# A change to a kernel

A Trainium2 kernel in raw Bass. Each change is traced through the code before it is run; then its result is given, and at the end why.

## The inputs

From the reference program:

~~~python
D_MODEL = 2048
BATCH = 1
SEQ = 256
DEPTH = 1
DEC_BATCH = 1
DEC_SEQ = 256
PAST_LEN = 128
RET_HEADS = 8
RET_DK = 128
RET_DV = 128
RET_QK = RET_HEADS * RET_DK
RET_WIDTH = RET_HEADS * RET_DV
CHUNK = 128
DIFF_HEADS = 8
DIFF_DQK = 64
DIFF_DV = 128
DIFF_QK = DIFF_HEADS * 2 * DIFF_DQK
DIFF_WIDTH = DIFF_HEADS * DIFF_DV
Q_BLOCK = 128
MIX_WIDTH = RET_WIDTH + DIFF_WIDTH
P_IN = 2 * RET_QK + 2 * RET_WIDTH + 2 * DIFF_QK + DIFF_WIDTH
PEER_HEADS = 8
PEER_NKEYS = 128
PEER_N = PEER_NKEYS * PEER_NKEYS
PEER_QDIM = 256
PEER_TOPK = 16
TOKEN_BLOCK = 128
EPS = 1e-6
kernel_name = "hybrid_retention_diffattn_peer_encoder"
_drawn_inputs = setup_inputs
def setup_inputs(seed: int = 0) -> dict:
    key = jax.random.key(seed)
    ks = jax.random.split(key, 32)
    f32 = jnp.float32
    nrm = lambda k, shape, s: jax.random.normal(k, shape, f32) * s
    base_logit = jnp.log(2.0 ** (5.0 + jnp.arange(RET_HEADS, dtype=f32)) - 1.0)
    return {
        "x_prompt": nrm(ks[0], (BATCH, SEQ, D_MODEL), 1.0),
        "x_sample": nrm(ks[1], (DEC_BATCH, DEC_SEQ, D_MODEL), 1.0),
        "c_prompt": nrm(ks[2], (BATCH, D_MODEL), 1.0),
        "c_sample": nrm(ks[3], (DEC_BATCH, D_MODEL), 1.0),
        "ada_w": nrm(ks[4], (DEPTH, D_MODEL, 6 * D_MODEL), 0.5 * D_MODEL ** -0.5),
        "ada_b": nrm(ks[5], (DEPTH, 6 * D_MODEL), 0.02),
        "mix_pre_w": 1.0 + nrm(ks[6], (DEPTH, D_MODEL), 0.02),
        "mix_post_w": 1.0 + nrm(ks[7], (DEPTH, D_MODEL), 0.02),
        "ffn_pre_w": 1.0 + nrm(ks[8], (DEPTH, D_MODEL), 0.02),
        "ffn_post_w": 1.0 + nrm(ks[9], (DEPTH, D_MODEL), 0.02),
        "w_in": nrm(ks[10], (DEPTH, D_MODEL, P_IN), D_MODEL ** -0.5),
        "w_out": nrm(ks[11], (DEPTH, MIX_WIDTH, D_MODEL), MIX_WIDTH ** -0.5),
        "ret_decay_fwd": base_logit[None] + nrm(ks[12], (DEPTH, RET_HEADS), 0.1),
        "ret_decay_bwd": base_logit[None] + nrm(ks[13], (DEPTH, RET_HEADS), 0.1),
        "ret_gn_w": 1.0 + nrm(ks[14], (DEPTH, RET_WIDTH), 0.02),
        "diff_lambda_q1": nrm(ks[15], (DEPTH, DIFF_DQK), 0.1),
        "diff_lambda_k1": nrm(ks[16], (DEPTH, DIFF_DQK), 0.1),
        "diff_lambda_q2": nrm(ks[17], (DEPTH, DIFF_DQK), 0.1),
        "diff_lambda_k2": nrm(ks[18], (DEPTH, DIFF_DQK), 0.1),
        "diff_subln_w": 1.0 + nrm(ks[19], (DEPTH, DIFF_DV), 0.02),
        "peer_w_query": nrm(ks[20], (DEPTH, D_MODEL, PEER_HEADS * PEER_QDIM), D_MODEL ** -0.5),
        "peer_sub_keys": nrm(ks[21], (DEPTH, PEER_HEADS, 2, PEER_NKEYS, PEER_QDIM // 2), (PEER_QDIM // 2) ** -0.5),
        "peer_u": nrm(ks[22], (DEPTH, PEER_N, D_MODEL), D_MODEL ** -0.5),
        "peer_v": nrm(ks[23], (DEPTH, PEER_N, D_MODEL), D_MODEL ** -0.5),
    }
def setup_inputs(seed=0):
    import zlib
    import numpy as np
    out = dict(_drawn_inputs(seed))
    spreads = {}
    factors = {'ffn_post_w': 8.0, 'ret_gn_w': 2.908}
    for name, (base, spread) in spreads.items():
        noise = np.random.default_rng([zlib.crc32(name.encode()), seed]).standard_normal(out[name].shape)
        drawn = base * np.exp(spread * noise) if base else spread * noise
        out[name] = __import__('jax').numpy.asarray(drawn.astype(out[name].dtype))
    for name, factor in factors.items():
        out[name] = (out[name] * factor).astype(out[name].dtype)
    return out
~~~

## The kernel

This version passes the check below. Parts that the changes do not touch are left out, as marked.

~~~python
import math
import numpy as np
P = 128
D = 2048
KD = D // P
SEQ = 256
GROUPS = 2
TPG = SEQ // P
NT = GROUPS * TPG
T = NT * P
HEADS = 8
DQK = 64
MODS = 6
NB = 512
ADA_BLOCKS = MODS * D // NB
EPS = 1e-6
LAM_INIT = 0.8 - 0.6 * math.exp(-0.3 * 0)
PEER_HEADS = 8
# ... lines 19 to 35 stand in the diff
        def sbuf(name, shape, dtype=f32):
# ... lines 37 to 47 stand in the diff
        x_sb = big_x[:, :].rearrange("p (t d) -> p t d", t=NT)
        h_t = big_h[:, :].rearrange("p (k t) -> p k t", k=KD)
        o_sb = big_h[:, :].rearrange("p (t d) -> p t d", t=NT)
        mix_t = big_m[:, :].rearrange("p (k t) -> p k t", k=KD)
        slab_t = big_w[:, 0:8192].rearrange("p (k c) -> p k c", k=KD)
        slab_v = big_w[:, 8192:14336].rearrange("p (k c) -> p k c", k=KD)
        def carver(arena):
            at = [0]
            def take(n):
                at[0] += n
                assert at[0] <= arena.shape[1], at[0]
                return arena[:, at[0] - n:at[0]]
            return take
        take = carver(small)
# ... lines 62 to 65 left out
        dist = take(2 * 384).rearrange("p (s u) -> p s u", s=2)
        decay_log = take(384)
        decay_tab = take(384)
        ret_p = take(GROUPS * 512).rearrange("p (g s t) -> p g s t", g=GROUPS, s=TPG)
        soft = take(4 * 512).rearrange("p (u m k) -> p u m k", u=4, m=2)
        attn = take(4 * SEQ).rearrange("p (u k) -> p u k", u=4)
# ... lines 72 to 84 stand in the diff
        bias_rows = small[0:GROUPS, 3 * NB:6 * NB].rearrange("g (r n) -> g r n", r=3)
        ada_ring = [big_w[:, 0:8192], big_m[:, :], big_h[:, :]]
        ada_ring = [a.rearrange("p (k n) -> p k n", k=KD) for a in ada_ring]
        wo_ring = [big_w[:, i * KD * WOC:(i + 1) * KD * WOC].rearrange("p (k n) -> p k n", k=KD) for i in range(2)]
        post1_sb, pre2_sb = (big_w[:, i * D:(i + 1) * D] for i in (0, 1))
# ... lines 90 to 99 stand in the diff
        nt_a, nt_b, nt_y = take(8), take(8), take(8)
        silu_c = take(2 * KD)
        silu_e = take(2 * KD)
# ... lines 103 to 106 left out
        lam = take(2)
        bn6 = take(NT * 6).rearrange("p (t s) -> p t s", t=NT)
        mv = take(NT * 2).rearrange("p (t s) -> p t s", t=NT)
# ... lines 110 to 129 stand in the diff
        best_v = take(NT * TOPK).rearrange("p (t k) -> p t k", t=NT)
        best_p = take(NT * TOPK).bitcast(u32).rearrange("p (t k) -> p t k", t=NT)
        part_u = take(NT * TOPK).bitcast(u32)
# ... lines 133 to 138 stand in the diff
        names = """consts rows_in x_in cols_in sumsq silu_e silu colsT cols_ev a1_cols lg_e lam_e lg_rdy
            ada_in0 ada_in1 ada_in2 ada_mm ada_row mod_out0 mod_out1 mod_out2 xs xtr xtr_act xtr_dve
            w_t_in w_v_in alibi_in proj proj_ev gate
# ... lines 142 to 148 stand in the diff
        def wait(eng, name, value):
            if not isinstance(value, int) or value > 0:
                eng.wait_ge(S[name], value)
        def wait_alone(eng, name, value):
            wait(eng, name, value)
            eng.sem_inc(S["spare"], 1)
        PRE1, GN, SUB = 4 * KD, 5 * KD, 5 * KD + HEADS
        MOD_ROWS = 2 * 2 * KD
        def groups_of(unit):
            return unit // TPG, unit % TPG
        @block.sync
# ... lines 160 to 166 stand in the diff
            def ada_load(n, r):
                sp.dma_start(ada_ring[r], ada_w[ds(n, 1)].rearrange("a p k n -> p (a k) n")).then_inc(S[f"ada_in{r}"], 16)
                sp.dma_start(bias_rows[:, r, :], ada_b[:, ds(n * NB, NB)].partition_broadcast(GROUPS)).then_inc(S[f"ada_in{r}"], 16)
            def mod_store(n, r):
                sp.wait_ge(S["ada_row"], n + 1)
                sp.dma_start(mod_d[:, ds(n * NB, NB)], mod_rows[:, r, :]).then_inc(S[f"mod_out{r}"], 16)
            for r in range(3):
                ada_load(r, r)
            for t in range(NT):
                sp.dma_start(x_sb[:, t, :], x[t * P:(t + 1) * P, :]).then_inc(S["x_in"], 16)
# ... lines 177 to 184 left out
            for g in range(GROUPS):
                sp.dma_start(cols_in[g * 2 * KD:(g + 1) * 2 * KD, :],
                             mod_d[g, 0:2 * D].rearrange("(r c) -> r c", c=P)).then_inc(S["cols_in"], 16)
            def slab_loads(h):
                wait(sp, "proj", 8 * (h - 1) + 4)
                sp.dma_start(slab_t, w_t[ds(h, 1)].rearrange("a p k n -> p (a k) n")).then_inc(S["w_t_in"], 16)
# ... lines 191 to 205 left out
            sp.dma_start(alibi, alibi_c[HEADS - 1]).then_inc(S["alibi_in"], 16)
            def wo_load(n, r):
                sp.dma_start(wo_ring[r], w_o[ds(n, 1)].rearrange("a p k n -> p (a k) n")).then_inc(S[f"wo_in{r}"], 16)
# ... lines 209 to 211 left out
            def coef_load(g):
                for dst, v in ((gate1_sb, 2), (shift2_sb, 3), (scale2_sb, 4)):
                    sp.dma_start(dst, mod_d[g:g + 1, v * D:(v + 1) * D].partition_broadcast(P)).then_inc(S["coef_in"], 16)
# ... lines 215 to 219 left out
            sp.wait_ge(S["wo_mm"], D // WOC * NT)
            sp.dma_start(post1_sb, post1.partition_broadcast(P)).then_inc(S["coef_in"], 16)
            sp.dma_start(pre2_sb, pre2.partition_broadcast(P)).then_inc(S["coef_in"], 16)
# ... lines 223 to 227 left out
            sp.dma_start(wq_ring[1], w_q[1]).then_inc(S["wq_in1"], 16)
            with sp.Fori(1, PEER_HEADS // 2) as i:
# ... lines 230 to 243 stand in the diff
            def ada_block(i, r):
                n = i * 3 + r
# ... lines 246 to 257 left out
            pe.wait_ge(S["consts"], 48)
            pe.wait_ge(S["cols_in"], 48)
            n_rows = MOD_ROWS + KD + HEADS + 1
            nc.tensor.transpose(bank(3)[:, 0:n_rows], cols_in[0:n_rows, :], ident[0:n_rows, 0:n_rows]).then_inc(S["colsT"], 1)
# ... lines 262 to 333 left out
            def out_transposes(a, w):
# ... lines 335 to 339 left out
                src = diff_o if w else ret_o
# ... lines 341 to 398 left out
            def route_head(i, r):
                hd = i * 2 + r
                wait(pe, f"wq_in{r}", 16 * (i + 1))
                for m in range(2):
                    wait(pe, "q_ev", 2 * (hd - 1) + m + 1)
                    for k in range(KD):
                        last = mm(bank(m), wq_ring[r][:, k, m * P:(m + 1) * P], h2_t[:, k, :], start=k == 0, stop=k == KD - 1)
                    last.then_inc(S["q_mm"], 1)
                for m in range(2):
                    wait(pe, "q_ev", 2 * hd + m + 1)
                    wait(pe, "sc_dve", 2 * (hd - 2) + m + 1)
# ... lines 410 to 415 left out
            for r in range(2):
                route_head(0, r)
# ... lines 418 to 423 stand in the diff
            act.wait_ge(S["consts"], 16 * 3)
            acti(silu_e, silu_c, ACT.Exp, scale=-1.0).then_inc(S["silu_e"], 1)
            act.wait_ge(S["lg_e"], 1)
            acti(lg_t[0], lg_t[0], ACT.Exp, scale=-1.0).then_inc(S["lg_e"], 1)
            act.wait_ge(S["lam_e"], 1)
            acti(lam_dot[:, 0:2], lam_dot[:, 0:2], ACT.Exp).then_inc(S["lam_e"], 1)
            for t in range(NT):
                act.wait_ge(S["x_in"], 16 * NT)
                wait(act, "sumsq", t)
                acti(psum[:, 4 * NB:8 * NB], x_sb[:, t, :], ACT.Square, accum_out=ss_x[:, t:t + 1]).then_inc(S["sumsq"], 1)
            act.wait_ge(S["colsT"], 1)
            acti(cols[:, 0:SUB + 1], bank(3)[:, 0:SUB + 1], ACT.Copy).then_inc(S["cols_ev"], 1)
            act.wait_ge(S["a1_cols"], 1)
            for k in range(0, KD, 2):
                act.wait_ge(S["xtr"], k + 1)
                for g in range(GROUPS):
                    last = acti(h_t[:, k, g * SEQ:(g + 1) * SEQ], bank(4 + k % 4)[:, g * SEQ:(g + 1) * SEQ], ACT.Identity,
                                scale=cols[:, (2 * g + 1) * KD + k:(2 * g + 1) * KD + k + 1],
                                bias=cols[:, 2 * g * KD + k:2 * g * KD + k + 1])
                last.then_inc(S["xtr_act"], 1)
            def decay_exp(a):
                act.wait_ge(S["dlog"], a + 1)
                wait(act, "ret_pd", 2 * a)
                acti(decay_tab, decay_log, ACT.Exp).then_inc(S["dtab"], 1)
            def evacuate(h, n):
                wait(act, "proj", 8 * h + n + 1)
                if n < 4:
                    wait(act, "ret_s" if n < 2 else "dif_s", 2 * h if n < 2 else 4 * h)
                    dst = (k_t, q_t, dk_t, dq_t)[n]
# ... lines 453 to 462 left out
            def soft_exp(a, u):
                wait(act, "dif_m", 4 * a + u // TPG * TPG + 2)
                for m in range(2):
                    last = acti(soft[:, u, m, :], soft[:, u, m, :], ACT.Exp, scale=DQK ** -0.5, bias=nmax[:, u, m:m + 1],
                                accum_out=esum[:, u, m:m + 1])
# ... lines 468 to 477 left out
            def out_evacuate(a, w):
                wait_alone(act, "out_t", 2 * a + w + 1)
                scale = sub_w if w else cols[:, ds(GN + a, 1)]
# ... lines 481 to 519 left out
            junk = psum[:, 4 * NB:8 * NB]
            for t in range(NT):
                wait(act, "o_sq", t)
                acti(junk, o_sb[:, t, :], ACT.Square, accum_out=ss_x[:, t:t + 1]).then_inc(S["o_sq"], 1)
# ... lines 524 to 529 left out
            for t in range(NT):
                act.wait_ge(S["x1"], t + 1)
                wait(act, "x1_sq", t)
                acti(junk, x_sb[:, t, :], ACT.Square, accum_out=ss_x[:, 4 + t:5 + t]).then_inc(S["x1_sq"], 1)
# ... lines 534 to 536 left out
            def query_evacuate(i):
                for r in range(2):
                    for m in range(2):
                        hd = i * 2 + r
                        wait(act, "q_mm", 2 * hd + m + 1)
                        wait(act, "sc_mm", 2 * (hd - 1) + m + 1)
                        acti(qt_sb[:, m, :], bank(m), ACT.Copy).then_inc(S["q_ev"], 1)
            query_evacuate(0)
            with act.Fori(1, PEER_HEADS // 2) as i:
# ... lines 546 to 562 stand in the diff
            chain = [0]
            def link(ins):
                chain[0] += 1
                ins.then_inc(S["dve"], 1)
                dve.wait_ge(S["dve"], chain[0])
            class Chain:
                def __init__(self, before, turn, per_turn):
                    self.base, self.n, self.per_turn = turn * per_turn + before, 0, per_turn
                def __call__(self, ins, alone=False):
                    self.n += 1
                    ins.then_inc(S["dve"], 1)
                    (wait_alone if alone else wait)(dve, "dve", self.base + self.n)
                def done(self):
                    assert self.n == self.per_turn, self.n
            def rsqrt(link, out_, v, y, a):
                link(vec.tensor_scalar(a.bitcast(i32), v.bitcast(i32), 1, None, ALU.logical_shift_right))
                link(vec.tensor_scalar(y.bitcast(i32), a.bitcast(i32), -1.0, float(RSQRT_MAGIC), ALU.mult, ALU.add))
                for n in range(4):
                    link(vec.scalar_tensor_tensor(a, y, -0.5, y, ALU.mult, ALU.mult))
                    link(vec.tensor_tensor(a, a, v, ALU.mult))
                    link(vec.scalar_tensor_tensor(out_ if n == 3 else y, a, 1.5, y, ALU.add, ALU.mult))
            RSQRT = 14
# ... lines 585 to 604 left out
            for n in range(2):
                last = vec.tensor_tensor_reduce(out=lam_in[:, 2 * n, :], in0=lam_in[:, 2 * n, :], in1=lam_in[:, 2 * n + 1, :],
                                                scale=1.0, scalar=0.0, op0=ALU.mult, op1=ALU.add, accum_out=lam_dot[:, n:n + 1])
# ... lines 608 to 774 left out
            def route_head(i, r, link):
                hd = i * 2 + r
                for m in range(2):
                    b = bank(2 + m + 4 * r)
                    wait_alone(dve, "sc_mm", 2 * hd + m + 1)
                    top16(lambda t: b[:, t * P:(t + 1) * P], lambda t: masked[:, t, 0:NKEYS], top_v[:, m], top_i[:, m], link)\
                        .then_inc(S["sc_dve"], 1)
                wait(dve, "sc_dve", 2 * hd + 2)
# ... lines 783 to 787 left out
                hot = onehot.rearrange("p (t k i) -> p t k i", t=NT, k=TOPK)
                for m in range(2):
                    op, by = (ALU.bitwise_and, TOPK - 1) if m else (ALU.logical_shift_right, 4)
                    link(vec.tensor_scalar(part_u, best_p.rearrange("p t k -> p (t k)"), by, None, op))
                    link(vec.tensor_copy(part_f, part_u))
                    link(vec.tensor_tensor(hot, part_f.rearrange("p (t k) -> p t k", t=NT).unsqueeze(3).to_broadcast(pairs),
# ... lines 794 to 802 stand in the diff
            with dve.Fori(0, PEER_HEADS // 2) as i:
                c = Chain(chain[0], i, 2 * PER_ROUTE)
                for r in range(2):
                    route_head(i, r, c)
# ... lines 807 to 910 stand in the diff
    dist = np.stack([np.maximum(rel, 0), np.maximum(-rel, 0)], 1).astype(np.float32)
    slopes = 2.0 ** (-8.0 * np.arange(1, HEADS + 1) / HEADS)
    q = np.arange(SEQ).reshape(TPG, P).T
# ... lines 914 to 920 stand in the diff
    def heads(*mats):
        return np.stack(mats, 3).transpose(2, 1, 0, 3, 4).reshape(HEADS, P, KD, len(mats) * P)
    def blocks(w, n):
        return w.reshape(KD, P, w.shape[1] // n, n).transpose(2, 1, 0, 3)
    a = {
# ... lines 926 to 931 left out
        "w_v": heads(rv, rg, dv),
        "w_o": blocks(i["w_out"][0], WOC),
        "w_q": blocks(i["peer_w_query"][0], 2 * P),
        "keys_t": i["peer_sub_keys"][0].transpose(3, 0, 1, 2).reshape(P, -1),
# ... lines 936 to 941 stand in the diff
def kernel(**inputs):
    import concourse.bacc as bacc
# ... lines 944 to 947 left out
    arrays, args = {}, []
    for name in _INS:
        a = np.ascontiguousarray(laid[name])
        arrays[f"in_{name}"] = a
# ... lines 952 to 957 stand in the diff
~~~

## The check

Each version is built for the chip and then run in the instruction-level simulator with its race detector on. The run must end, and the outputs must be finite and agree with the reference within bounds. A version can fail by a data race, a semaphore race, a deadlock, NaN or inf, wrong values, a read of memory that it has not written, or a refusal by the build. The simulator fills memory that was never written with NaN and refuses most reads of bytes that still belong to an earlier tile.

## Change 1, to the kernel above

~~~diff
--- before.py
+++ after.py
@@ -19,17 +19,21 @@
 NKEYS = 128
 TOPK = 16
 SLOTS = PEER_HEADS * TOPK
-BATCH = 4
-BATCHES = SLOTS // BATCH
 WOC = 256
 RSQRT_MAGIC = 0x5F3759DF
 LOWEST = -3.0e38
+GATHERED = 1
+DT = NT - GATHERED
+ND = DT * P
+RING = 4
+HALF = D // 2
+PAIRS = NKEYS // 2
 def build_program(nc, x, ct, ada_w, ada_b, rows, w_t, w_v, w_o, w_q, keys_t, decay, lams, post1, pre2, post2,
-                  u_tab, v_tab, ident_c, dist_c, alibi_c, iota_c, out, mod_d):
+                  u_t, u_tab, v_tab, ident_c, dist_c, alibi_c, iota_c, out, mod_d, g_d, w_d):
     import concourse.bass as bass
     from concourse import mybir
     from contextlib import ExitStack
-    f32, i32, u32 = mybir.dt.float32, mybir.dt.int32, mybir.dt.uint32
+    f32, i32, u32, f32r = mybir.dt.float32, mybir.dt.int32, mybir.dt.uint32, mybir.dt.float32r
     ALU, ACT, AX = mybir.AluOpType, mybir.ActivationFunctionType, mybir.AxisListType.X
     ds = bass.ds
     with ExitStack() as ctx:
@@ -37,11 +41,16 @@
             return ctx.enter_context(nc.sbuf_tensor("sb_" + name, shape, dtype))
         def semaphore(name):
             return ctx.enter_context(nc.semaphore(name))
-        big_x = sbuf("x", [P, NT * D])
-        big_h = sbuf("h", [P, NT * D])
-        big_m = sbuf("m", [P, NT * D])
-        big_w = sbuf("w", [P, 14336])
+        base = (nc.sbuf_base + 31) // 32 * 32
+        sizes = [NT * D, NT * D, NT * D, 14336]
+        arena = sbuf("arena", [P, sum(sizes)])
+        X0, H0, M0, W0 = (sum(sizes[:n]) for n in range(4))
+        big_x, big_h, big_m, big_w = (arena[:, a:a + n] for a, n in zip((X0, H0, M0, W0), sizes))
         small = sbuf("small", [P, 11264])
+        def placed(name, at, shape, dtype=f32):
+            return nc.alloc_sbuf_tensor_at("sb_" + name, shape, dtype, offset=base + 4 * at)
+        def rounded(name, at, shape):
+            return placed(name, at, shape, f32r)
         ident = sbuf("ident", [P, P])
         cols = sbuf("cols", [P, 96])
         tiny = sbuf("tiny", [P, 512])
@@ -72,13 +81,14 @@
         attn_t = take(4 * SEQ).rearrange("p (u s q) -> p u s q", u=4, s=TPG)
         alibi = take(2 * SEQ).rearrange("p (t k) -> p t k", t=TPG)
         take = carver(small)
-        eidx = take(NT * SLOTS).bitcast(u32).rearrange("p (t s) -> p t s", t=NT)
-        gates = take(NT * SLOTS).rearrange("p (t s) -> p t s", t=NT)
         keys_sb = take(2 * PEER_HEADS * NKEYS)
         qt_sb = take(2 * T).rearrange("p (m t) -> p m t", m=2)
         masked = take(NT * 256).rearrange("p (t j) -> p t j", t=NT)
         cand = take(NT * 256).rearrange("p (t j) -> p t j", t=NT)
         onehot = take(NT * 256)
+        slot_keys = take(2 * NT * SLOTS).rearrange("p (m t s) -> p m t s", m=2, t=NT)
+        eidx = small[:, 8192:8704].bitcast(u32).rearrange("p (t s) -> p t s", t=NT)
+        gates = small[:, 8704:9216].rearrange("p (t s) -> p t s", t=NT)
         mod_rows = small[0:GROUPS, 0:3 * NB].rearrange("g (r n) -> g r n", r=3)
         cols_in = small[:, 6 * NB + 256:6 * NB + 384]
         lam_in = small[:, 6 * NB:6 * NB + 4 * DQK].rearrange("p (v d) -> p v d", v=4)
@@ -90,10 +100,29 @@
         gate1_sb, scale2_sb, shift2_sb = (big_w[:, i * D:(i + 1) * D] for i in (4, 5, 6))
         wq_ring = [big_w[:, 4096:8192], big_w[:, 8192:12288]]
         wq_ring = [w.rearrange("p (k n) -> p k n", k=KD) for w in wq_ring]
-        h2_t = mix_t
-        u_ring = big_m[:, :].rearrange("p (r d) -> p r d", r=BATCH)
-        v_ring = big_w[:, 0:BATCH * D].rearrange("p (r d) -> p r d", r=BATCH)
-        gate2_sb, post2_sb, out_sb = (big_w[:, i * D:(i + 1) * D] for i in range(BATCH, BATCH + 3))
+        h2_t = placed("h2_t", M0, [P, KD, T])
+        gather_ring = small[:, 0:RING * D].rearrange("p (r d) -> p r d", r=RING)
+        by_slot = small[:, 0:3 * ND].rearrange("p (v n) -> p v n", v=3)
+        hot = small[:, 9216:11264].rearrange("p (r v x k) -> p r v x k", r=2, v=2, x=4)
+        table_sb = arena[:, H0 + D:H0 + D + NKEYS * P].rearrange("p (i n) -> p i n", i=NKEYS)
+        at = H0 + D
+        raw_ring = placed("raw_ring", at, [P, 2, D])
+        at += 2 * D
+        g_ring = arena[:, at:at + 2 * ND].rearrange("p (r n) -> p r n", r=2)
+        gelu_sb = arena[:, at + 2 * ND:at + 4 * ND].rearrange("p (r n) -> p r n", r=2)
+        w_ring = arena[:, at + 4 * ND:at + 6 * ND].rearrange("p (r n) -> p r n", r=2)
+        at += 6 * ND
+        raw_hi = rounded("raw_hi", at, [P, 2, D])
+        raw_lo = rounded("raw_lo", at + 2 * D, [P, 2, D])
+        at = W0 + D
+        h2_hi = rounded("h2_hi", at, [P, KD, ND])
+        h2_lo = rounded("h2_lo", at + KD * ND, [P, KD, ND])
+        wraw_ring = placed("wraw_ring", at, [P, 2, 2, ND])
+        w_hi = rounded("w_hi", at + 4 * ND, [P, 2, 2, ND])
+        w_lo = rounded("w_lo", at + 8 * ND, [P, 2, 2, ND])
+        y_dense = arena[:, at + 12 * ND:at + 12 * ND + DT * D].rearrange("p (t d) -> p t d", t=DT)
+        acc = big_h[:, 0:D]
+        gate2_sb, post2_sb, out_sb, out2_sb = (small[:, i * D:(i + 1) * D] for i in range(4))
         take = carver(tiny)
         ss_x = take(8)
         rstd_x = take(8)
@@ -110,20 +139,18 @@
         nmax = take(4 * 2).rearrange("p (u m) -> p u m", u=4)
         esum = take(4 * 2).rearrange("p (u m) -> p u m", u=4)
         coef = take(4 * 2).rearrange("p (u m) -> p u m", u=4)
-        iota16 = take(16)
-        stage_u = [take(BATCH).bitcast(u32) for _ in range(2)]
-        stage_v = [take(BATCH).bitcast(u32) for _ in range(2)]
-        hid = take(BATCH)
-        hid_whole = take(BATCH)
-        act_h = take(BATCH)
-        w_slot = take(BATCH)
+        iota = sbuf("iota", [P, NKEYS])
+        iota16 = iota[:, 0:TOPK]
+        stage = [take(RING).bitcast(u32) for _ in range(2)]
+        hid = take(RING)
         ss_out = take(4)
         dif_ss = take(4)
         sub_w = take(1)
+        hid_all = take(SLOTS)
         take = carver(sbuf("ret_out", [P, 8 * P]))
         ret_o = take(NT * P).rearrange("p (t c) -> p t c", t=NT)
         diff_o = take(NT * P).rearrange("p (t c) -> p t c", t=NT)
-        take = carver(sbuf("tops", [P, 896]))
+        take = carver(sbuf("tops", [P, 960]))
         top_v = take(2 * NT * TOPK).rearrange("p (m t k) -> p m t k", m=2, t=NT)
         top_i = take(2 * NT * TOPK).bitcast(u32).rearrange("p (m t k) -> p m t k", m=2, t=NT)
         top_if = take(2 * NT * TOPK).rearrange("p (m t k) -> p m t k", m=2, t=NT)
@@ -133,6 +160,7 @@
         part_f = take(NT * TOPK)
         pick = take(2 * NT * TOPK).rearrange("p (m t k) -> p m t k", m=2, t=NT)
         soft_e = take(NT * TOPK)
+        pair_id = take(NT * TOPK).rearrange("p (t k) -> p t k", t=NT)
         psum = ctx.enter_context(nc.psum_tensor("ps_all", [P, 8 * NB], f32))
         def bank(i):
             return psum[:, i * NB:(i + 1) * NB]
@@ -142,7 +170,9 @@
             dlog dtab ret_s ret_pd ret_v ret_n dif_s dif_sd dif_m dif_e dif_c dif_t dif_te dif_v dif_sq dif_n out_t out_te
             wo_in0 wo_in1 wo_mm wo_act wo_dve coef_in o_sq x1 x1_sq h2 grp_done h2tr h2tr_ev
             wq_in0 wq_in1 key_in q_mm q_ev sc_mm sc_dve gl_in gl_exp eidx_rdy
-            stage u_in0 u_in1 u_in2 u_in3 v_in0 v_in1 v_in2 v_in3 u_dot hid v_acc gelu w_rdy g2_in h2_ps acc_sq y y_out
+            h2_hi h2_lo g_fin bs_t bs_ev g_hot g_mm g_ev g_out ru_in0 ru_in1 rg_in0 rg_in1 raw_hi raw_lo up_mm gelu w_rdy w_out0 w_out1
+            h2_ps stage gr_in0 gr_in1 gr_in2 gr_in3 gr_used hid_rdy hid_gelu slot_w
+            rv_in0 rv_in1 rw_in0 rw_in1 whi wlo down_mm down_ev acc_sq y y_out fin_in
             dve act spare""".split()
         S = {n: semaphore("s_" + n) for n in names}
         block = ctx.enter_context(nc.Block())
@@ -160,7 +190,7 @@
         def _(sp):
             sp.dma_start(silu_c, ct).then_inc(S["consts"], 16)
             sp.dma_start(ident[:, :], ident_c).then_inc(S["consts"], 16)
-            sp.dma_start(iota16, iota_c).then_inc(S["consts"], 16)
+            sp.dma_start(iota[:, :], iota_c).then_inc(S["consts"], 16)
             sp.dma_start(lg_all, decay.partition_broadcast(P)).then_inc(S["rows_in"], 16)
             sp.dma_start(lam_in, lams.partition_broadcast(P)).then_inc(S["rows_in"], 16)
             sp.dma_start(cols_in[MOD_ROWS:MOD_ROWS + KD + HEADS + 1, :], rows).then_inc(S["cols_in"], 16)
@@ -230,14 +260,53 @@
                 for r in range(2):
                     sp.wait_ge(S["q_mm"], 2 * (i * 2 + r - 1))
                     sp.dma_start(wq_ring[r], w_q[ds(i * 2 + r, 1)].rearrange("a p k n -> p (a k) n")).then_inc(S[f"wq_in{r}"], 16)
-            sp.wait_ge(S["q_mm"], 2 * PEER_HEADS)
-            sp.dma_start(post2_sb, post2.partition_broadcast(P)).then_inc(S["rows_in"], 16)
+            for t in range(DT):
+                sp.wait_ge(S["g_ev"], 32 * (t + 1) + 4)
+                sp.dma_start(g_d[:, :, t * P:(t + 1) * P].rearrange("i j n -> j i n"), table_sb).then_inc(S["g_out"], 16)
+            sp.wait_ge(S["g_out"], 16 * DT + 1)
+            def up_loads(n, r):
+                wait(sp, "raw_lo", n - 1)
+                sp.dma_start(raw_ring[:, r, :], u_t[ds(n, 1)].rearrange("a p d -> p (a d)")).then_inc(S[f"ru_in{r}"], 16)
+                wait(sp, "w_rdy", n + 1)
+                sp.dma_start(g_ring[:, r, :], g_d[ds(n, 1)].rearrange("a p n -> p (a n)")).then_inc(S[f"rg_in{r}"], 16)
+            def up_store(n, r):
+                sp.wait_ge(S["w_rdy"], n + 3)
+                sp.dma_start(w_d[ds(n, 1)].rearrange("a p n -> p (a n)"), w_ring[:, r, :]).then_inc(S[f"w_out{r}"], 16)
+            for r in range(2):
+                up_loads(r, r)
+            with sp.Fori(1, NKEYS // 2) as i:
+                for r in range(2):
+                    up_loads(2 * i + r, r)
+                    up_store(2 * i + r - 2, r)
+            for r in range(2):
+                up_store(NKEYS - 2 + r, r)
+            for r in range(2):
+                sp.wait_ge(S[f"w_out{r}"], 16 * NKEYS // 2)
+            def down_loads(half, m, r, n):
+                wait(sp, "raw_lo", NKEYS + n - 1)
+                v = v_tab[ds(m * 2 * P, 2 * P), ds(half * HALF, HALF)].rearrange("(e p) d -> p e d", e=2)
+                sp.dma_start(raw_ring[:, r, :].rearrange("p (e d) -> p e d", e=2), v).then_inc(S[f"rv_in{r}"], 16)
+                wait(sp, "wlo", n - 1)
+                sp.dma_start(wraw_ring[:, r, :, :], w_d[ds(2 * m, 2)].rearrange("e p n -> p e n")).then_inc(S[f"rw_in{r}"], 16)
+            sp.wait_ge(S["up_mm"], NKEYS)
+            for r in range(2):
+                down_loads(0, r, r, r)
+            with sp.Fori(1, PAIRS // 2) as i:
+                for r in range(2):
+                    down_loads(0, 2 * i + r, r, 2 * i + r)
+            with sp.Fori(0, PAIRS // 2) as i:
+                for r in range(2):
+                    down_loads(1, 2 * i + r, r, PAIRS + 2 * i + r)
+            sp.wait_ge(S["gr_used"], 2 * SLOTS + RING)
+            sp.dma_start(post2_sb, post2.partition_broadcast(P)).then_inc(S["fin_in"], 16)
             for t in range(NT):
                 g = t // TPG
-                sp.dma_start(gate2_sb, mod_d[g:g + 1, 5 * D:6 * D].partition_broadcast(P)).then_inc(S["g2_in"], 16)
-                sp.wait_ge(S["y"], t + 2)
-                sp.dma_start(out[t * P:(t + 1) * P, :], out_sb).then_inc(S["y_out"], 16)
-            sp.wait_ge(S["y_out"], 16 * NT + 1)
+                if t % TPG == 0:
+                    wait(sp, "y", t)
+                    sp.dma_start(gate2_sb, mod_d[g:g + 1, 5 * D:6 * D].partition_broadcast(P)).then_inc(S["fin_in"], 16)
+                sp.wait_ge(S["y"], t + 1)
+                sp.dma_start(out[t * P:(t + 1) * P, :], out2_sb if t % 2 else out_sb).then_inc(S["y_out"], 16)
+            sp.wait_ge(S["y_out"], 16 * NT)
         @block.tensor
         def _(pe):
             mm = nc.tensor.matmul
@@ -418,6 +487,61 @@
             with pe.Fori(1, PEER_HEADS // 2) as i:
                 for r in range(2):
                     route_head(i, r)
+            pe.wait_ge(S["g_fin"], 1)
+            for v, src in enumerate((slot_keys[:, 0], slot_keys[:, 1], gates)):
+                for t in range(DT):
+                    last = nc.tensor.transpose(bank(4 + v)[:, t * P:(t + 1) * P], src[:, GATHERED + t, :], ident[:, :])
+            last.then_inc(S["bs_t"], 1)
+            pe.wait_ge(S["bs_ev"], 1)
+            with pe.Fori(0, DT * P // 16) as i:
+                for s in range(4):
+                    n = i * 4 + s
+                    wait(pe, "g_hot", n + 1)
+                    wait(pe, "g_ev", n + 1)
+                    for x in range(4):
+                        last = mm(bank(4 + s)[:, x * P:(x + 1) * P], hot[:, s % 2, 1, x, :], hot[:, s % 2, 0, x, :],
+                                  start=True, stop=True)
+                    last.then_inc(S["g_mm"], 1)
+            def split_products(b, parts, start, stop):
+                (a_hi, a_lo), (b_hi, b_lo) = parts
+                mm(b, a_hi, b_hi, start=start, stop=False)
+                mm(b, a_hi, b_lo, start=False, stop=False)
+                return mm(b, a_lo, b_hi, start=False, stop=stop)
+            pe.wait_ge(S["h2_lo"], 1)
+            with pe.Fori(0, NKEYS // 2) as i:
+                for r in range(2):
+                    n = 2 * i + r
+                    wait(pe, "raw_lo", n + 1)
+                    wait(pe, "gelu", n + 1)
+                    for k in range(KD):
+                        e = slice(k * P, (k + 1) * P)
+                        last = split_products(bank(4 + r)[:, 0:ND], ((raw_hi[:, r, e], raw_lo[:, r, e]), (h2_hi[:, k, :], h2_lo[:, k, :])),
+                                              k == 0, k == KD - 1)
+                    last.then_inc(S["up_mm"], 1)
+            def down_pair(n, r, first, final):
+                wait(pe, "raw_lo", NKEYS + n + 1)
+                wait(pe, "wlo", n + 1)
+                for e in range(2):
+                    start, stop = first and e == 0, final and e == 1
+                    for t in range(DT):
+                        toks = slice(t * P, (t + 1) * P)
+                        hi, lo = w_hi[:, r, e, toks], w_lo[:, r, e, toks]
+                        for w, vs in ((hi, raw_hi), (hi, raw_lo), (lo, raw_hi)):
+                            for b in range(2):
+                                cols_ = slice(e * HALF + b * NB, e * HALF + (b + 1) * NB)
+                                last = mm(bank(2 * t + b), w, vs[:, r, cols_], start=start and w is hi and vs is raw_hi,
+                                          stop=stop and w is lo)
+                last.then_inc(S["down_mm"], 1)
+            for half in range(2):
+                if half:
+                    pe.wait_ge(S["down_ev"], 2 * DT)
+                for r in range(2):
+                    down_pair(half * PAIRS + r, r, r == 0, False)
+                with pe.Fori(1, PAIRS // 2 - 1) as i:
+                    for r in range(2):
+                        down_pair(half * PAIRS + 2 * i + r, r, False, False)
+                for r in range(2):
+                    down_pair((half + 1) * PAIRS - 2 + r, r, False, r == 1)
         @block.scalar
         def _(act):
             acti = nc.scalar.activation
@@ -546,17 +670,68 @@
                 query_evacuate(i)
             act.wait_ge(S["gl_in"], 1)
             acti(gates, gates, ACT.Exp).then_inc(S["gl_exp"], 1)
-            with act.Fori(0, NT) as t:
-                wait_alone(act, "u_dot", t * SLOTS + BATCH)
-                wait_alone(act, "acc_sq", t + 1)
-                acti(psum[:, 0:D], o_sb[:, ds(t, 1), :].rearrange("p a d -> p (a d)"), ACT.Copy).then_inc(S["h2_ps"], 1)
-                with act.Fori(0, BATCHES) as b:
-                    n = t * BATCHES + b
-                    wait_alone(act, "w_rdy", n + 1)
-                    wait(act, "hid", n + 2)
-                    acti(act_h, hid_whole, ACT.Gelu).then_inc(S["gelu"], 1)
-                wait(act, "v_acc", t * SLOTS + SLOTS + BATCH)
-                acti(psum[:, 0:D], psum[:, D:2 * D], ACT.Square, accum_out=ss_out[:, 0:1]).then_inc(S["acc_sq"], 1)
+            act.wait_ge(S["q_mm"], 2 * PEER_HEADS)
+            acti(h2_hi[:, :, :], h2_t[:, :, GATHERED * P:T], ACT.Copy).then_inc(S["h2_hi"], 1)
+            act.wait_ge(S["sc_dve"], 2 * PEER_HEADS)
+            acti(psum[:, 0:D], o_sb[:, 0, :], ACT.Copy).then_inc(S["h2_ps"], 1)
+            act.wait_ge(S["bs_t"], 1)
+            acti(by_slot, psum[:, 4 * NB:7 * NB].rearrange("p (v n) -> p v n", v=3)[:, :, 0:ND], ACT.Copy).then_inc(S["bs_ev"], 1)
+            act.wait_ge(S["h2_lo"], 1)
+            with act.Fori(0, DT) as t:
+                with act.Fori(0, P // 16) as q:
+                    for s in range(4):
+                        n = t * 32 + q * 4 + s
+                        if s == 0:
+                            wait_alone(act, "g_out", 16 * t + 1)
+                        wait_alone(act, "g_mm", n + 3)
+                        acti(table_sb[:, :, ds(q * 16 + s * 4, 4)], bank(4 + s).rearrange("p (x i) -> p i x", x=4), ACT.Copy)\
+                            .then_inc(S["g_ev"], 1)
+            def high_part(n, r, sem, count):
+                wait(act, f"{sem}_in{r}", count)
+                return acti(raw_hi[:, r, :], raw_ring[:, r, :], ACT.Copy)
+            def up_gelu(n, r):
+                wait(act, "up_mm", n + 1)
+                wait(act, "w_rdy", n + 1)
+                acti(gelu_sb[:, r, :], bank(4 + r)[:, 0:ND], ACT.Gelu).then_inc(S["gelu"], 1)
+            for r in range(2):
+                high_part(r, r, "ru", 16).then_inc(S["raw_hi"], 1)
+            with act.Fori(1, NKEYS // 2) as i:
+                for r in range(2):
+                    n = 2 * i + r
+                    wait(act, "up_mm", n - 1)
+                    high_part(n, r, "ru", 16 * (i + 1)).then_inc(S["raw_hi"], 1)
+                    up_gelu(n - 2, r)
+            for r in range(2):
+                up_gelu(NKEYS - 2 + r, r)
+            act.wait_ge(S["hid_rdy"], SLOTS // RING + 1)
+            acti(hid_all, hid_all, ACT.Gelu).then_inc(S["hid_gelu"], 1)
+            def down_parts(n, r, uses):
+                wait(act, "down_mm", n - 1)
+                high_part(n, r, "rv", 16 * (uses + 1)).then_inc(S["raw_hi"], 1)
+                wait(act, f"rw_in{r}", 16 * (uses + 1))
+                acti(w_hi[:, r, :, :], wraw_ring[:, r, :, :], ACT.Copy).then_inc(S["whi"], 1)
+            def down_evacuate(half):
+                act.wait_ge(S["down_mm"], (half + 1) * PAIRS)
+                for t in range(DT):
+                    last = acti(y_dense[:, t, half * HALF:(half + 1) * HALF], psum[:, 2 * t * NB:2 * (t + 1) * NB], ACT.Copy)
+                    last.then_inc(S["down_ev"], 2)
+            for r in range(2):
+                down_parts(r, r, 0)
+            with act.Fori(1, PAIRS // 2) as i:
+                for r in range(2):
+                    down_parts(2 * i + r, r, i)
+            for r in range(2):
+                down_parts(PAIRS + r, r, PAIRS // 2)
+            down_evacuate(0)
+            with act.Fori(1, PAIRS // 2) as i:
+                for r in range(2):
+                    down_parts(PAIRS + 2 * i + r, r, PAIRS // 2 + i)
+            down_evacuate(1)
+            act.wait_ge(S["down_ev"], 4 * DT)
+            act.wait_ge(S["gr_used"], 2 * SLOTS + RING)
+            for t in range(NT):
+                wait(act, "acc_sq", t)
+                acti(junk, acc if t == 0 else y_dense[:, t - 1, :], ACT.Square, accum_out=ss_out[:, t:t + 1]).then_inc(S["acc_sq"], 1)
         @block.vector
         def _(dve):
             vec = nc.vector
@@ -794,9 +969,11 @@
                                            iota16.unsqueeze(1).unsqueeze(1).to_broadcast(pairs), ALU.is_equal))
                     link(vec.tensor_tensor(hot, hot, top_if[:, m].unsqueeze(2).to_broadcast(pairs), ALU.mult))
                     link(vec.tensor_reduce(pick[:, m], hot, axis=AX, op=ALU.add))
-                link(vec.scalar_tensor_tensor(pick[:, 0].rearrange("p t k -> p (t k)"), pick[:, 0].rearrange("p t k -> p (t k)"),
+                link(vec.scalar_tensor_tensor(pair_id.rearrange("p t k -> p (t k)"), pick[:, 0].rearrange("p t k -> p (t k)"),
                                               float(NKEYS), pick[:, 1].rearrange("p t k -> p (t k)"), ALU.mult, ALU.add), alone=True)
-                vec.tensor_copy(eidx[:, :, ds(hd * TOPK, TOPK)], pick[:, 0])
+                for m in range(2):
+                    vec.tensor_copy(slot_keys[:, m, :, ds(hd * TOPK, TOPK)], pick[:, m])
+                vec.tensor_copy(eidx[:, :, ds(hd * TOPK, TOPK)], pair_id)
                 link(vec.tensor_tensor(gates[:, :, ds(hd * TOPK, TOPK)], best_v, best_v[:, :, 0:1].to_broadcast([P, NT, TOPK]),
                                        ALU.subtract))
             PER_ROUTE = 3 * 3 + 4 + 10 + 1 + 0
@@ -807,104 +984,112 @@
                 c.done()
             chain[0] += PEER_HEADS * PER_ROUTE
             dve.sem_inc(S["gl_in"], 1)
-            dve.sem_inc(S["eidx_rdy"], 1)
             dve.wait_ge(S["gl_exp"], 1)
             by_head = gates.rearrange("p t (h k) -> p (t h) k", k=TOPK)
             sums = soft_e[:, 0:NT * PEER_HEADS]
             link(vec.tensor_reduce(sums, by_head, axis=AX, op=ALU.add))
             link(vec.reciprocal(sums, sums))
             link(vec.tensor_tensor(by_head, by_head, sums.unsqueeze(2).to_broadcast([P, NT * PEER_HEADS, TOPK]), ALU.mult))
-            dve.sem_inc(S["u_dot"], BATCH)
-            dve.sem_inc(S["v_acc"], BATCH)
-            dve.sem_inc(S["hid"], 1)
-            dve.sem_inc(S["w_rdy"], 1)
-            dve.sem_inc(S["acc_sq"], 1)
-            dve.sem_inc(S["y_out"], 1)
-            dve.sem_inc(S["y"], 1)
-            acc = psum[:, D:2 * D]
-            def dot(n, j):
+            dve.sem_inc(S["g_fin"], 1)
+            dve.wait_ge(S["h2_hi"], 1)
+            vec.tensor_tensor(h2_lo[:, :, :], h2_t[:, :, GATHERED * P:T], h2_hi[:, :, :].bitcast(f32), ALU.subtract).then_inc(S["h2_lo"], 1)
+            for name, n in (("g_ev", 4), ("g_mm", 2), ("g_out", 1), ("gelu", 2), ("gr_used", RING), ("hid_rdy", 1), ("w_rdy", 2)):
+                dve.sem_inc(S[name], n)
+            dve.wait_ge(S["bs_ev"], 1)
+            with dve.Fori(0, DT * P // 16) as i:
+                for s in range(4):
+                    wait_alone(dve, "g_mm", i * 4 + s + 1)
+                    for x in range(4):
+                        tok = [by_slot[:, v, ds(i * 16 + s * 4 + x, 1)] for v in range(3)]
+                        vec.tensor_scalar(hot[:, s % 2, 0, x, :], iota[:, :], tok[0], None, ALU.is_equal)
+                        last = vec.tensor_scalar(hot[:, s % 2, 1, x, :], iota[:, :], tok[1], tok[2], ALU.is_equal, ALU.mult)
+                    last.then_inc(S["g_hot"], 1)
+            def low_part(n, r):
+                wait(dve, "raw_hi", n + 1)
+                vec.tensor_tensor(raw_lo[:, r, :], raw_ring[:, r, :], raw_hi[:, r, :].bitcast(f32), ALU.subtract).then_inc(S["raw_lo"], 1)
+            def up_weights(n, r, uses):
+                wait(dve, "gelu", n + 3)
+                wait(dve, f"rg_in{r}", 16 * (uses + 1))
+                wait(dve, f"w_out{r}", 16 * uses)
+                vec.tensor_tensor(w_ring[:, r, :], gelu_sb[:, r, :], g_ring[:, r, :], ALU.mult).then_inc(S["w_rdy"], 1)
+            def dot(i, j):
                 if j == 0:
-                    wait_alone(dve, "hid", n + 1)
-                wait(dve, f"u_in{j}", 16 * (n + 1))
-                vec.tensor_tensor_reduce(out=u_ring[:, j, :], in0=u_ring[:, j, :], in1=psum[:, 0:D], scale=1.0, scalar=0.0,
-                                         op0=ALU.mult, op1=ALU.add, accum_out=hid[:, j:j + 1]).then_inc(S["u_dot"], 1)
-            def batch_dots(n):
-                wait(dve, "u_dot", (n + 2) * BATCH)
-                vec.tensor_copy(hid_whole, hid).then_inc(S["hid"], 1)
-            def weights(t, b, n):
-                wait(dve, "gelu", n + 1)
-                wait_alone(dve, "v_acc", n * BATCH + BATCH)
-                vec.tensor_tensor(w_slot, act_h, gates[:, ds(t, 1), ds(b * BATCH, BATCH)].rearrange("p a k -> p (a k)"), ALU.mult)\
-                    .then_inc(S["w_rdy"], 1)
-                wait(dve, "w_rdy", n + 2)
-            def accumulate(n, j):
-                wait(dve, f"v_in{j}", 16 * (n + 1))
-                wait(dve, "v_acc", n * BATCH + BATCH + j)
-                vec.scalar_tensor_tensor(acc, v_ring[:, j, :], w_slot[:, j:j + 1], acc, ALU.mult, ALU.add).then_inc(S["v_acc"], 1)
-            dve.wait_ge(S["rows_in"], 64)
-            with dve.Fori(0, NT) as t:
-                wait_alone(dve, "y", t + 1)
-                vec.memset(acc, 0.0)
-                wait(dve, "h2_ps", t + 1)
-                for j in range(BATCH):
-                    dot(t * BATCHES, j)
-                batch_dots(t * BATCHES)
-                with dve.Fori(1, BATCHES) as b:
-                    n = t * BATCHES + b
-                    for j in range(BATCH):
-                        dot(n, j)
-                        if j == 0:
-                            weights(t, b - 1, n - 1)
-                        if j == BATCH - 1:
-                            batch_dots(n)
-                        accumulate(n - 1, j)
-                n = t * BATCHES + BATCHES - 1
-                weights(t, BATCHES - 1, n)
-                for j in range(BATCH):
-                    accumulate(n, j)
-                c = Chain(chain[0], t, 1 + RSQRT + 2)
-                wait(dve, "acc_sq", t + 2)
-                c(vec.tensor_scalar(nt_a[:, 0:1], ss_out[:, 0:1], 1.0 / D, EPS, ALU.mult, ALU.add))
-                rsqrt(c, nt_y[:, 4:5], nt_a[:, 0:1], nt_y[:, 0:1], nt_b[:, 0:1])
-                wait_alone(dve, "g2_in", 16 * (t + 1))
-                wait_alone(dve, "y_out", 16 * t + 1)
-                c(vec.scalar_tensor_tensor(out_sb, acc, nt_y[:, 4:5], gate2_sb, ALU.mult, ALU.mult))
-                c(vec.tensor_tensor(out_sb, out_sb, post2_sb, ALU.mult))
-                c.done()
-                vec.tensor_tensor(out_sb, out_sb, x_sb[:, ds(t, 1), :].rearrange("p a d -> p (a d)"), ALU.add).then_inc(S["y"], 1)
+                    wait_alone(dve, "hid_rdy", i + 1)
+                wait(dve, f"gr_in{j}", 16 * (i + 1))
+                vec.tensor_tensor_reduce(out=gather_ring[:, j, :], in0=gather_ring[:, j, :], in1=psum[:, 0:D], scale=1.0, scalar=0.0,
+                                         op0=ALU.mult, op1=ALU.add, accum_out=hid[:, j:j + 1]).then_inc(S["gr_used"], 1)
+            def dots_done(i):
+                wait_alone(dve, "gr_used", (i + 2) * RING)
+                vec.tensor_copy(hid_all[:, ds(i * RING, RING)], hid).then_inc(S["hid_rdy"], 1)
+            dve.wait_ge(S["h2_ps"], 1)
+            for r in range(2):
+                low_part(r, r)
+            for j in range(2):
+                dot(0, j)
+            for j in range(2, RING):
+                low_part(j, j % 2)
+                dot(0, j)
+                up_weights(j - 2, j % 2, 0)
+            dots_done(0)
+            with dve.Fori(1, SLOTS // RING) as i:
+                for j in range(RING):
+                    n = i * RING + j
+                    wait(dve, "up_mm", n - 1)
+                    low_part(n, j % 2)
+                    dot(i, j)
+                    up_weights(n - 2, j % 2, i * 2 + j // 2 - 1)
+                dots_done(i)
+            for r in range(2):
+                up_weights(NKEYS - 2 + r, r, NKEYS // 2 - 1)
+            vec.memset(acc, 0.0)
+            dve.wait_ge(S["hid_gelu"], 1)
+            link(vec.tensor_tensor(hid_all, hid_all, gates[:, 0, :], ALU.mult))
+            def down_low(n, r):
+                wait(dve, "down_mm", n - 1)
+                low_part(NKEYS + n, r)
+                wait(dve, "whi", n + 1)
+                vec.tensor_tensor(w_lo[:, r, :, :], wraw_ring[:, r, :, :], w_hi[:, r, :, :].bitcast(f32), ALU.subtract).then_inc(S["wlo"], 1)
+            def accumulate(i, j):
+                wait(dve, f"gr_in{j}", 16 * (SLOTS // RING + i + 1))
+                wait_alone(dve, "gr_used", SLOTS + RING + i * RING + j)
+                vec.scalar_tensor_tensor(acc, gather_ring[:, j, :], hid_all[:, ds(i * RING + j, 1)], acc, ALU.mult, ALU.add)\
+                    .then_inc(S["gr_used"], 1)
+            for j in range(RING):
+                down_low(j, j % 2)
+                accumulate(0, j)
+            with dve.Fori(1, SLOTS // RING) as i:
+                for j in range(RING):
+                    down_low(i * RING + j, j % 2)
+                    accumulate(i, j)
+            dve.wait_ge(S["acc_sq"], NT)
+            link(vec.tensor_scalar(nt_a[:, 0:NT], ss_out[:, 0:NT], 1.0 / D, EPS, ALU.mult, ALU.add))
+            rsqrt(link, nt_y[:, 4:4 + NT], nt_a[:, 0:NT], nt_y[:, 0:NT], nt_b[:, 0:NT])
+            for t in range(NT):
+                y = acc if t == 0 else y_dense[:, t - 1, :]
+                o = out2_sb if t % 2 else out_sb
+                if t % TPG == 0:
+                    dve.wait_ge(S["fin_in"], 16 * (2 + t // TPG))
+                    link(vec.tensor_tensor(gate2_sb, gate2_sb, post2_sb, ALU.mult))
+                wait(dve, "y_out", 16 * (t - 1))
+                link(vec.scalar_tensor_tensor(o, y, nt_y[:, 4 + t:5 + t], gate2_sb, ALU.mult, ALU.mult))
+                vec.tensor_tensor(o, o, x_sb[:, t, :], ALU.add).then_inc(S["y"], 1)
         @block.gpsimd
         def _(pool):
-            def stage_index(dst, t, b):
-                nc.gpsimd.tensor_copy(dst, eidx[:, ds(t, 1), ds(b * BATCH, BATCH)].rearrange("p a k -> p (a k)")).then_inc(S["stage"], 1)
-            def gather(table, ring, stage, sem, j):
-                pool.indirect_dma_start(out=ring[:, j, :], out_offset=None, in_=table,
-                                        in_offset=bass.IndirectOffsetOnAxis(ap=stage[:, j:j + 1], axis=0)).then_inc(S[f"{sem}{j}"], 16)
-            def gathers(t, b, u_parity, v_parity):
-                n = t * BATCHES + b
-                copies = t * 2 * BATCHES + 2 * b
-                if u_parity is not None:
-                    stage_index(stage_u[u_parity], t, b)
-                if v_parity is not None:
-                    stage_index(stage_v[v_parity], t, b - 1)
-                wait_alone(pool, "stage", copies + (u_parity is not None))
-                for j in range(BATCH):
-                    if u_parity is not None:
-                        wait_alone(pool, "u_dot", n * BATCH + j + 1)
-                        gather(u_tab, u_ring, stage_u[u_parity], "u_in", j)
-                    if v_parity is not None:
-                        wait_alone(pool, "v_acc", (n - 1) * BATCH + j + 1)
-                        gather(v_tab, v_ring, stage_v[v_parity], "v_in", j)
-            pool.wait_ge(S["eidx_rdy"], 1)
-            pool.wait_ge(S["q_mm"], 2 * PEER_HEADS)
-            with pool.Fori(0, NT) as t:
-                gathers(t, 0, 0, None)
-                with pool.Fori(0, BATCHES // 2 - 1) as i:
-                    gathers(t, 2 * i + 1, 1, 0)
-                    gathers(t, 2 * i + 2, 0, 1)
-                gathers(t, BATCHES - 1, 1, 0)
-                gathers(t, BATCHES, None, 1)
+            def gathers(table, before, i, parity):
+                nc.gpsimd.tensor_copy(stage[parity], eidx[:, 0, ds(i * RING, RING)]).then_inc(S["stage"], 1)
+                wait_alone(pool, "stage", before + i + 1)
+                for j in range(RING):
+                    wait_alone(pool, "gr_used", (before + i) * RING + j + 1)
+                    pool.indirect_dma_start(out=gather_ring[:, j, :], out_offset=None, in_=table,
+                                            in_offset=bass.IndirectOffsetOnAxis(ap=stage[parity][:, j:j + 1], axis=0))\
+                        .then_inc(S[f"gr_in{j}"], 16)
+            pool.wait_ge(S["g_hot"], DT * P // 4)
+            for before, table in ((0, u_tab), (SLOTS // RING, v_tab)):
+                with pool.Fori(0, SLOTS // RING // 2) as i:
+                    for parity in range(2):
+                        gathers(table, before, 2 * i + parity, parity)
 _INS = ["x", "ct", "ada_w", "ada_b", "rows", "w_t", "w_v", "w_o", "w_q", "keys_t", "decay", "lams", "post1", "pre2", "post2",
-        "u_tab", "v_tab", "ident", "dist", "alibi", "iota"]
+        "u_t", "u_tab", "v_tab", "ident", "dist", "alibi", "iota"]
 def constants():
     s = np.arange(P)[:, None]
     rel = np.arange(384)[None, :] - P - s
@@ -914,7 +1099,7 @@
     away = np.abs(q[:, :, None] - np.arange(SEQ)[None, None, :])
     alibi = (-slopes[:, None, None, None] * DQK ** 0.5 * away[None]).astype(np.float32)
     return {"ident": np.eye(P, dtype=np.float32), "dist": dist, "alibi": alibi,
-            "iota": np.tile(np.arange(TOPK, dtype=np.float32), (P, 1))}
+            "iota": np.tile(np.arange(NKEYS, dtype=np.float32), (P, 1))}
 def lay_out(i):
     w_in = i["w_in"][0].reshape(KD, P, 7, HEADS, P)
     rq, rk, rv, rg, dq, dk, dv = (w_in[:, :, n] for n in range(7))
@@ -936,6 +1121,7 @@
         "decay": np.stack([i["ret_decay_fwd"][0], i["ret_decay_bwd"][0]], 1).reshape(1, -1),
         "lams": np.concatenate([i["diff_lambda_q1"], i["diff_lambda_k1"], i["diff_lambda_q2"], i["diff_lambda_k2"]], 1),
         "post1": i["mix_post_w"], "pre2": i["ffn_pre_w"], "post2": i["ffn_post_w"],
+        "u_t": i["peer_u"][0].reshape(NKEYS, NKEYS, KD, P).transpose(0, 3, 2, 1).reshape(NKEYS, P, -1),
         "u_tab": i["peer_u"][0], "v_tab": i["peer_v"][0],
     }
     return {**a, **constants()}
@@ -952,6 +1138,8 @@
         args.append(nc.dram_tensor(f"in_{name}", a.shape, mybir.dt.from_np(a.dtype), kind="ExternalInput").ap())
     out = nc.dram_tensor("out_0", (T, D), mybir.dt.float32, kind="ExternalOutput").ap()
     mod_d = nc.dram_tensor("mod_scratch", (GROUPS, MODS * D), mybir.dt.float32).ap()
-    build_program(nc, *args, out, mod_d)
+    g_d = nc.dram_tensor("table_scratch", (NKEYS, P, ND), mybir.dt.float32).ap()
+    w_d = nc.dram_tensor("weights_scratch", (NKEYS, P, ND), mybir.dt.float32).ap()
+    build_program(nc, *args, out, mod_d, g_d, w_d)
     got = run_bass_kernel_spmd(nc, [arrays], core_ids=[0]).results[0]["out_0"]
     return got[0:SEQ][None], got[SEQ:T][None]
~~~

### Trace

1. Hunks in order.
- Constants: `DT=3`, `ND=384`, `RING=4`, `HALF=1024`, `PAIRS=64`; new arguments `u_t`, `g_d`, `w_d`; dtype `f32r`.
- One `arena` of 38912 words replaces four tensors: X0=0, H0=8192, M0=16384, W0=24576. `placed` and `rounded` alias tensors at `base + 4*at`.
- `small` is re-carved: `keys_sb` from 0, `slot_keys` added, `eidx` and `gates` at 8192:9216.
- New views: `gather_ring`, `by_slot`, `hot`, `table_sb`, the raw, g and w rings, the hi/lo parts, `y_dense`, `acc`, final rows.
- `iota` [128,128], `hid_all`, `tops` grown to 960, new semaphores.
- SP: table stores, up and down loads, final stores. PE: transposes, table matmuls, split products. ACT, DVE, Pool: new PEER pipeline. Host: `u_t`, two scratch tensors.

2. Space. Arena 155648 B and small 45056 B are unchanged. Added: `iota` 512 B and `tops` 256 B. The sum is 155648+45056+512 (ident)+384 (cols)+2048 (tiny)+4096 (ret_out)+3840 (tops)+512 (iota) = 212096 B, under about 208 KiB. `tiny` loses 40 words and gains 12+128. Its earlier takes are partly left out, so its total cannot be formed. `tops` holds 832+64=896 of its 960 words.

3. Layouts.
- `small`: keys 0:2048, qt 2048:3072, masked, cand and onehot to 6144, `slot_keys` 6144:7168.
- `table_sb` spans 10240:26624 of the arena. `h2_hi` starts at 26624 and `h2_lo` ends at 38912, the arena's end.
- The rings run from 10240 to 14336+2304+8192=24832, below 26624.
- `y_dense` spans 31232:37376 and `acc` spans 8192:10240.

4. Does `table_sb` overwrite live data? It covers `o_sb` tiles 1 to 3, `h2_t` and the start of `big_w`. ACT waits `h2_lo >= 1` before its first table copy, and that DVE op follows `h2_hi`, so both readers of `h2_t` are complete. `q_mm >= 16` closes PE's reads of `h2_t` and `wq_ring`, which `h2_hi` overwrites.

5. Does `by_slot` (small 0:1152) overwrite `keys_sb` early? ACT waits `bs_t`, which PE raises after `g_fin`. `g_fin` follows every `sc_mm` wait on DVE, so the keys are finished.

6. `h2_ps` writes banks 0 to 3 after `sc_dve >= 16`. `dot` reads them until `hid_rdy` reaches 33. Down matmuls write banks 0 to 5 after `wlo >= 1`, which DVE raises after all dots and after `hid_gelu`, so that reuse is ordered.

7. Table loop, 96 groups.
- Pre-increments are `g_ev` +4, `g_mm` +2 and `g_out` +1.
- PE group n waits `g_ev >= n+1`, so group 4 needs 5, the evacuation of group 0 from bank 4.
- ACT waits `g_mm >= n+3`, that is group n done.
- DVE waits `g_mm >= n+1`, that is group n-2 done, the last reader of slot `s % 2`.
- SP waits 36, 68 and 100; the final `g_ev` is 100.
- ACT for t=1 waits `g_out >= 17`, one store done.
- PE's first table matmul waits `bs_ev`, which covers the transposes in banks 4 to 6.

8. Are the pre-increments ordered with their waits? They are issued on DVE after the `h2_lo` op is dispatched. Each real increment follows them causally. `g_mm` needs `g_hot`, which comes later on DVE. `g_ev`, `g_out` and `gelu` descend from `g_mm`. `gr_used`, `hid_rdy` and `w_rdy` are incremented by DVE itself.

9. Up phase.
- SP starts after `g_out >= 49`, so the table is stored before `raw_ring` is overwritten.
- Load n waits `raw_lo >= n-1`, which implies `raw_hi` of n-2. The g load waits `w_rdy >= n+1`, the weights of n-2.
- ACT's hi n and DVE's lo n wait `up_mm >= n-1`. For the prologue `low_part(2)` and `low_part(3)` there is no such wait, but `raw_hi >= 3` comes from ACT after `up_mm >= 1`, which covers it.
- `uses` for n=4, j=0 is 1, so block 2 waits `rg_in0 >= 32` and `w_out0 >= 16`. The tail with `uses=63` waits 1024 and 1008, both reachable.
- Cycle test: SP `up_loads(2)` waits `w_rdy >= 3`. DVE reaches `up_weights(0)` after `low_part(2)`, whose raw load was issued before that wait. `up_store(0)` then precedes `up_weights(2)`, so no cycle forms.

10. Gathers. Pool starts at `g_hot >= 96`, after DVE's reads of `by_slot` and PE's reads of `slot_keys`. `gather_ring` ends at 8192, short of `eidx`. Does a `stage` copy overwrite indices still in use? Stage copy i follows the wait on `gr_used >= 4(i-1)+4`, the consumption of batch i-2. Those gathers are complete, so the parity slot is free. The final `gr_used` is 4+256=260, equal to `2*SLOTS+RING`.

11. Down phase.
- SP waits `up_mm >= 128` and both `w_out` at 1024 before writing `wraw_ring` over `h2_hi`.
- `rv_in` counts 32 uses per half; ACT's `uses` runs 0, 1..31, 32, 33..63.
- `down_parts(65)` waits `down_mm >= 64`, then `down_evacuate(0)` raises `down_ev` to 6, which releases PE.
- Each bank holds one accumulation group, with `start` only on the first hi·hi matmul.
- `memset(acc)` overwrites `o_sb` tile 0 after `h2_ps`, and the `link` after it precedes the accumulate.
- `junk` covers banks 4 to 7 after `down_ev >= 12`.

12. Final stores: can `y_out` be met by the wrong DMA?
- SP issues store t after `y >= t+1`, and all four stores increment the one semaphore `y_out`.
- DVE at t=2 waits `y_out >= 16`, meaning store 0 from `out_sb` is done.
- Store 1 is issued after `y >= 2` with no wait on store 0, so stores 0 and 1 can be in flight together.
- The Trainium skill, DMA: Bandwidth & Descriptors, states that two in-flight DMAs on one semaphore can fill each other's count, and that HWDGE completion is not FIFO per issuing engine.
- At t=2 DVE first waits `fin_in >= 48`. SP issues that load after store 1, but issue order is not completion order, and `fin_in` says nothing about store 0.
- So 16 can come from store 1, or from a mix of both. At t=3, `y_out >= 32` can likewise be met with store 2 counted instead of store 1.
- The removed code used one `out_sb` and waited for each store before the next `y`, so only one store was in flight.

13. `fin_in`: the wait for 32 covers both loads, and the third load is issued after `y >= 2`, so 48 is unambiguous.

14. Legality. ACT and DVE write `float32r` tiles that PE reads, and no DMA has a `float32r` destination. The `g_d` store has a last dim of 128 contiguous elements on both sides, about 1024 descriptors per engine. The matmul output width 384 is within one bank. Whether `base` equals the arena's address depends on the allocator and is not shown.

15. Weighing. The pipelines close on their counts. The open fault is the wait `y_out >= 16*(t-1)` with two stores outstanding on one semaphore, present by construction at t=2. The overwrite of `out_sb` under an unfinished store follows from that wait, so the semaphore fault is met first. The forecast is a semaphore race.

Verdict before the run: it fails with a semaphore race (chance of passing: 17 in 100).

### Result

The version passed the check.

## Why change 1 passed

A near version read memory that it had not written, or went out of bounds:

~~~text
RuntimeError: Attempt to read data for sbuf tensor sb_h2_same_49 (id: 10) accessed memory that's potentially conflicting with
  - sb_arena (line 41, 
~~~

From that version to this one:

~~~diff
--- before.py
+++ after.py
@@ -43,8 +43,9 @@
             return ctx.enter_context(nc.semaphore(name))
         base = (nc.sbuf_base + 31) // 32 * 32
-        sizes = [NT * D, NT * D, NT * D, 14336, 11264]
+        sizes = [NT * D, NT * D, NT * D, 14336]
         arena = sbuf("arena", [P, sum(sizes)])
-        X0, H0, M0, W0, S0 = (sum(sizes[:n]) for n in range(5))
-        big_x, big_h, big_m, big_w, small = (arena[:, a:a + n] for a, n in zip((X0, H0, M0, W0, S0), sizes))
+        X0, H0, M0, W0 = (sum(sizes[:n]) for n in range(4))
+        big_x, big_h, big_m, big_w = (arena[:, a:a + n] for a, n in zip((X0, H0, M0, W0), sizes))
+        small = sbuf("small", [P, 11264])
         def placed(name, at, shape, dtype=f32):
             return nc.alloc_sbuf_tensor_at("sb_" + name, shape, dtype, offset=base + 4 * at)
@@ -100,6 +101,5 @@
         wq_ring = [big_w[:, 4096:8192], big_w[:, 8192:12288]]
         wq_ring = [w.rearrange("p (k n) -> p k n", k=KD) for w in wq_ring]
-        h2_t = mix_t
-        h2_same = placed("h2_same", M0, [P, KD, T])
+        h2_t = placed("h2_t", M0, [P, KD, T])
         gather_ring = small[:, 0:RING * D].rearrange("p (r d) -> p r d", r=RING)
         by_slot = small[:, 0:3 * ND].rearrange("p (v n) -> p v n", v=3)
@@ -993,5 +993,5 @@
             dve.sem_inc(S["g_fin"], 1)
             dve.wait_ge(S["h2_hi"], 1)
-            vec.tensor_tensor(h2_lo[:, :, :], h2_same[:, :, GATHERED * P:T], h2_hi[:, :, :].bitcast(f32), ALU.subtract).then_inc(S["h2_lo"], 1)
+            vec.tensor_tensor(h2_lo[:, :, :], h2_t[:, :, GATHERED * P:T], h2_hi[:, :, :].bitcast(f32), ALU.subtract).then_inc(S["h2_lo"], 1)
             for name, n in (("g_ev", 4), ("g_mm", 2), ("g_out", 1), ("gelu", 2), ("gr_used", RING), ("hid_rdy", 1), ("w_rdy", 2)):
                 dve.sem_inc(S[name], n)
~~~

Two places were closest to breaking.

The first is the alias at `M0`. The near version kept `h2_t = mix_t`, a view of `arena`, and `h2_lo` read the same bytes as `h2_same`, a name with no printed writer. The message names that pair: `sb_h2_same_49` "potentially conflicting with" `sb_arena`. The rule is the simulator's refusal to read bytes that belong to another tensor. `h2_t = placed("h2_t", M0, [P, KD, T])` gives readers and, likely, the writers (left out) one name.

The second is `y_out`, shared by stores 0 and 1. At t=2 DVE first passes `dve.wait_ge(S["fin_in"], 16 * (2 + t // TPG))`, that is 48. SP issues the `gate2_sb` load behind it after both stores. The Trainium skill, DMA: Bandwidth & Descriptors, states that each SDMA engine consumes descriptors in ring order and that its semaphore write lands only after that engine's earlier writes. All three transfers have 128 rows outermost, which by that page gives 16 engines. So 48 implies that both stores have finished and `y_out` already stands at 32, before store 2 is issued. This is likely why no race was reported. The page still advises one semaphore per in-flight slot, and the chip case is not run.

The trace in hindsight. Step 12 went wrong at "`fin_in` says nothing about store 0". It took the warning that HWDGE completion is not FIFO as general. The page's example is a later 1-engine DMA against an earlier 16-engine one. The step never worked out the engine count. The stores `out[t * P:(t + 1) * P, :]` and the load into `gate2_sb` via `partition_broadcast(P)` each have 128 rows outermost and sit on SP's queue in the order store 0, store 1, load. The claims that at t=2 "16 can come from store 1, or from a mix of both" and that at t=3 the 32 can be met "with store 2 counted instead of store 1" fail for the same reason, and the fault that step 15 calls "present by construction at t=2" falls with them.

No step asked under which name the `placed` tensors are written. Step 4 treated `h2_t` by address only, though that line and the read that uses it are what remove the named pair; the only other difference from the failing version is that `small` moved out of `arena`.

In step 2, `tiny` loses 48 words (16+8+8+16), not 40. The sum of 212096 B recounts correctly.

To carry over. Before calling two DMAs on one semaphore a race, look for a wait on a later DMA of the same queue and work out how many engines each transfer uses. When a change aliases SBUF bytes with `alloc_sbuf_tensor_at`, check that each new name is written under that name before it is read.
